# A change to a kernel

A Trainium2 kernel in raw Bass. Each change is traced through the code before it is run; then its result is given, and at the end why.

## The inputs

From the reference program:

~~~python
D_MODEL = 1024
BATCH = 1
SEQ = 128
DEPTH = 2
DEC_BATCH = 1
DEC_SEQ = 512
PAST_LEN = 128
GRID_W = 64
HEAD_DIM = 64
BLOCK = 128
ROPE_THETA = 10000.0
RET_HEADS = 4
RET_WIDTH = RET_HEADS * HEAD_DIM
GQA_HEADS = 4
GQA_KV_HEADS = 2
GQA_WIDTH = GQA_HEADS * HEAD_DIM
SSD_HEADS = 4
SSD_HEAD_DIM = 64
SSD_INNER = SSD_HEADS * SSD_HEAD_DIM
SSD_GROUPS = 2
SSD_STATE = 128
SSD_CONV = 3
SSD_CONV_DIM = SSD_INNER + 2 * SSD_GROUPS * SSD_STATE
SWA_HEADS = 4
SWA_KV_HEADS = 2
SWA_WIDTH = SWA_HEADS * HEAD_DIM
WINDOW = 128
MIX_WIDTH = RET_WIDTH + GQA_WIDTH + SSD_INNER + SWA_WIDTH
D_FF = -(-(8 * D_MODEL) // (3 * 256)) * 256
IN_SPLITS = (RET_WIDTH, RET_WIDTH, RET_WIDTH, RET_WIDTH,
             GQA_WIDTH, GQA_KV_HEADS * HEAD_DIM, GQA_KV_HEADS * HEAD_DIM,
             SSD_INNER, SSD_CONV_DIM, 2 * SSD_HEADS,
             SWA_WIDTH, SWA_KV_HEADS * HEAD_DIM, SWA_KV_HEADS * HEAD_DIM)
IN_WIDTH = sum(IN_SPLITS)
ALPHA = (2.0 * DEPTH) ** 0.25
~~~

The reference program's inputs, by name, type and shape:

~~~text
x_prompt: float32 [1, 128, 1024]
x_sample: float32 [1, 512, 1024]
cache_gqa_k: float32 [1, 2, 128, 2, 64]
cache_gqa_v: float32 [1, 2, 128, 2, 64]
cache_swa_k: float32 [1, 2, 128, 2, 64]
cache_swa_v: float32 [1, 2, 128, 2, 64]
state_ret: float32 [1, 2, 2, 4, 64, 64]
state_ssd: float32 [1, 2, 2, 4, 64, 128]
c: float32 [1, 1024]
c_ctx: float32 [1024]
ada_w: float32 [2, 1024, 6144]
ada_b: float32 [2, 6144]
w_in: float32 [2, 1024, 3080]
ret_decay: float32 [2, 2, 4]
ret_gn_g: float32 [2, 256]
gqa_q_norm: float32 [2, 64]
gqa_k_norm: float32 [2, 64]
ssd_conv_w: float32 [2, 3, 768]
ssd_conv_b: float32 [2, 768]
ssd_dt_bias: float32 [2, 2, 4]
ssd_a_log: float32 [2, 2, 4]
ssd_d: float32 [2, 4]
ssd_norm_g: float32 [2, 256]
swa_sink: float32 [2, 4]
w_out: float32 [2, 1024, 1024]
ln1_g: float32 [2, 1024]
ln1_b: float32 [2, 1024]
w_ffn_in: float32 [2, 1024, 5632]
w_ffn_out: float32 [2, 2816, 1024]
ln2_g: float32 [2, 1024]
ln2_b: float32 [2, 1024]
~~~

## The kernel

This version passes the check below. Parts that the changes do not touch are left out, as marked.

~~~python
from contextlib import ExitStack
import numpy as np
import concourse.bass as bass
from concourse import mybir
F32 = mybir.dt.float32
F32R = mybir.dt.float32r
ACT = mybir.ActivationFunctionType
ALU = mybir.AluOpType
AX = mybir.AxisListType.X
DM, DEPTH, HD, P = 1024, 2, 64, 128
CTX, LAT = 128, 512
TOK = CTX + LAT
NT = TOK // P
LT = LAT // P
CT = LT
KD = DM // P
HALF = TOK // 2
GRID_W = 64
# ... lines 19 to 22 left out
NMOD = 6 * DM // P
# ... lines 24 to 27 left out
IN_SLABS = [("x", [(1792, 2048)], False), ("b", [(2048, 2304)], False), ("c", [(2304, 2560)], False),
            ("z", [(1536, 1792), (2560, 2568)], True), ("wq", [(2568, 2824)], True), ("wkv", [(2824, 3080)], True),
            ("gq", [(1024, 1280)], True), ("gkv", [(1280, 1536)], True), ("rq", [(0, 256)], False),
# ... lines 31 to 37 stand in the diff
    GROUPS_BEFORE.append(GROUPS_BEFORE[-1] + (NT if _tok else 4))
K_OUT = NIN
K_FF = [K_OUT + KD]
K_DN = []
# ... lines 42 to 51 left out
CONST_COLS = _n
# ... lines 53 to 69 left out
    rows, cols = (n // GRID_W).astype(np.float32), (n % GRID_W).astype(np.float32)
# ... lines 71 to 80 left out
def build(nc, x_prompt, x_sample, cache_gqa_k, cache_gqa_v, cache_swa_k, cache_swa_v, state_ret, state_ssd,
# ... lines 82 to 89 left out
    def at(offset, name, cols, dt=F32, rows=P):
        assert name not in names and offset + cols * 4 <= room, (name, offset + cols * 4, room)
        names.add(name)
        return nc.alloc_sbuf_tensor_at(name, [rows, cols], dt, offset=offset)
    def fixed(name, cols, dt=F32, rows=P):
        nonlocal base
        t = at(base, name, cols, dt, rows)
        base += cols * 4 + 31 & ~31
        return t
    cst = fixed("cst", CONST_COLS)
    h_hi = fixed("h_hi", KD * TOK, F32R)[:].rearrange("p (k t) -> p k t", k=KD)
    h_lo = fixed("h_lo", KD * TOK, F32R)[:].rearrange("p (k t) -> p k t", k=KD)
# ... lines 102 to 110 stand in the diff
    norm_g = fixed("norm_g", 256)
    gn_g = fixed("gn_g", 256)
    ck = [fixed(f"ck{i}", P) for i in range(2)]
    s0 = fixed("s0", 256)[:].rearrange("p (r j e) -> p r j e", r=2, j=2)
    decay = fixed("decay", 12)
    dec = fixed("dec", 5 * 12)[:].rearrange("p (i n) -> p i n", i=5)
    kdec = fixed("kdec", 8)
    dec513 = fixed("dec513", 2)
# ... lines 119 to 121 left out
    sink = fixed("sink", 4)
    nsink = fixed("nsink", 4)
    arena = base
    def region(start):
        here = [arena + start]
        def put(name, cols, dt=F32, rows=P):
            t = at(here[0], name, cols, dt, rows)[:]
            here[0] += cols * 4 + 31 & ~31
            return t
        return put, here
# ... lines 132 to 138 left out
    PAD = TOK + 4
    CON = LAT + 2
    r1, at1 = region(after0)
    xbc_in = r1("xbc_in", 6 * PAD).rearrange("p (m t) -> p m t", m=6)
# ... lines 143 to 146 left out
    at_xb = at1[0] - arena
    xb = r1("xb", NT * 512).rearrange("p (t c) -> p t c", t=NT)
# ... lines 149 to 154 stand in the diff
    yi = r1("yi", 512)
    small = r1("small", 20 * 40).rearrange("p (i c) -> p i c", i=20)
    r2, _ = region(after0)
# ... lines 158 to 160 left out
    r2, _ = region(at_xb)
# ... lines 162 to 171 left out
    after3 = at3[0] - arena
# ... lines 173 to 183 left out
    r4b, _ = region(0)
    rsq = r4b("rsq", NT * 256).rearrange("p (t c) -> p t c", t=NT)
    rstat = r4b("rstat", 4 * 20).rearrange("p (i c) -> p i c", i=4)
    r4c, _ = region(0)
    toep_b = r4c("toep_b", GRID)
    r4d, _ = region(NT * 384 * 4 + 6 * P * 4)
# ... lines 190 to 192 left out
    r7, _ = region(after3 + 27136 + 512)
# ... lines 194 to 196 left out
    r8, _ = region(after0)
# ... lines 198 to 200 left out
    ln_at = x_at - 2 * DM * 4
    x = at(arena + x_at, "x", NT * DM)[:].rearrange("p (t d) -> p t d", t=NT)
    ln_gb = at(arena + ln_at, "ln_gb", 2 * DM)[:].rearrange("p (i d) -> p i d", i=2)
    r5, at5 = region(0)
    NP = max(FF_PARTS)
    a_hi = r5("a_hi", NP * TOK, F32R).rearrange("p (k t) -> p k t", k=NP)
    a_lo = r5("a_lo", NP * TOK, F32R).rearrange("p (k t) -> p k t", k=NP)
# ... lines 208 to 216 stand in the diff
    ln_r = r6("ln_r", 3 * NT).rearrange("p (i t) -> p i t", i=3)
    assert at6[0] - arena <= ln_at, (at6[0] - arena, ln_at)
# ... lines 219 to 221 left out
    ident, ones, upper, lower = k_("ident"), k_("ones"), k_("upper"), k_("lower")
    ps = ctx.enter_context(nc.psum_tensor("ps", [P, 8 * 512], F32))[:]
    bank = [ps[:, 512 * b:512 * (b + 1)] for b in range(8)]
    sems = {}
    def sem(name):
        sems[name] = ctx.enter_context(nc.semaphore(name))
        return sems[name]
    start_in = sem("start_in")
    params_in = sem("params_in")
    x_spilled = sem("x_spilled")
# ... lines 232 to 238 stand in the diff
    params_turned = sem("params_turned")
    params_ready = sem("params_ready")
    cond_ready = sem("cond_ready")
    mod_ready = sem("mod_ready")
# ... lines 243 to 248 left out
    conv_mid = sem("conv_mid")
# ... lines 250 to 275 left out
    mix_ready = sem("mix_ready")
# ... lines 277 to 291 left out
    ret_d = sem("ret_dve")
    ret_a = sem("ret_act")
# ... lines 294 to 302 left out
    back_done = sem("back_done")
    back_ready = sem("back_ready")
    back_turned = sem("back_turned")
    res_added = sem("res_added")
# ... lines 307 to 310 left out
    gate_done = sem("gate_done")
    up_done = sem("up_done")
    silu_ready = sem("silu_ready")
    act_ready = sem("act_ready")
    ahi_ready = sem("ahi_ready")
    alo_ready = sem("alo_ready")
    out_sent = sem("out_sent")
    dve_step = sem("dve_step")
    act_step = sem("act_step")
    pool_step = sem("pool_step")
# ... lines 321 to 337 stand in the diff
    nc.all_engine_barrier(sems_to_clear=range(numbers[0], numbers[-1] + 1))
    with nc.Block() as block:
        @block.sync
        def _(sp):
            n_param = [0]
            def param(out, in_):
                sp.dma_start(out, in_).then_inc(params_in, 16)
# ... lines 345 to 365 stand in the diff
            for h in range(4, 6):
                param(qk_gain[:, h * HD:(h + 1) * HD], lrow(gqa_k_norm).to_broadcast([P, HD]))
            param(norm_g[:], lrow(ssd_norm_g).to_broadcast([P, 256]))
# ... lines 369 to 378 left out
            for i, (kc, vc, v) in enumerate(((cache_swa_k, cache_swa_v, w_v), (cache_gqa_k, cache_gqa_v, g_v))):
                param(ck[i][:], kc[0, bass.ds(l, 1)].rearrange("l s h d -> s (l h d)"))
                param(v[:, 5, :], vc[0, bass.ds(l, 1)].rearrange("l s h d -> s (l h d)"))
            sr = state_ret[0].rearrange("l r (j g) d e -> g l d (r j) e", g=2)
# ... lines 383 to 409 stand in the diff
                    sp.dma_start(ln_gb[:, 0, :], lrow(ln1_g).to_broadcast([P, DM])).then_inc(ln_in[0], 16)
                    sp.dma_start(ln_gb[:, 1, :], lrow(ln1_b).to_broadcast([P, DM])).then_inc(ln_in[0], 16)
            up_v = w_ffn_in.rearrange("l (k p) (u c) -> p (l k) u c", p=P, u=2)
            dn_v = w_ffn_out.rearrange("l (k p) c -> p (l k) c", p=P)
            first_ff = 0
            for part, nf in enumerate(FF_PARTS):
                with sp.Fori(0, (nf) // 2) as pair:
                    i = pair * 2
                    for b in range(2):
                        sp.wait_ge(lo_ready, i + (K_FF[part] + b - 1))
                        dst = raw[b][:, 0:KD * 2 * P].rearrange("p (k u c) -> p k u c", k=KD, u=2)
                        for u in range(2):
# ... lines 422 to 427 stand in the diff
                    sp.dma_start(ln_gb[:, 1, :], lrow(ln2_b).to_broadcast([P, DM])).then_inc(ln_in[1], 16)
                with sp.Fori(0, (KD) // 2) as pair:
                    m = pair * 2
                    for b in range(2):
                        sp.wait_ge(lo_ready, m + (K_DN[part] + b - 1))
                        sp.dma_start(slab(raw[b], nf, P),
                                     dn_v[:, bass.ds(l * NFF + first_ff, nf), bass.ds(m * P + b * P, P)]
# ... lines 435 to 441 stand in the diff
                elif any(K_FF[i] <= q < K_DN[i] for i in range(len(FF_PARTS))):
                    total += 32
# ... lines 444 to 455 left out
        def slab_read(eng, k):
            if k < NIN:
                return eng.wait_ge(in_done, GROUPS_BEFORE[k + 1])
            if k < K_FF[0]:
                return eng.wait_ge(back_done, 2 * (k - K_OUT + 1) + START)
# ... lines 461 to 478 left out
        def split_lo(eng, k, i=None):
            n, b = slab_size(k), k % 2
            eng.wait_ge(hi_ready, k + 1 if i is None else i + (k + 1))
            eng.tensor_tensor(w_lo[b][:, 0:n], raw[b][:, 0:n], w_hi[b][:, 0:n].bitcast(F32),
                              ALU.subtract).then_inc(lo_ready, 1)
# ... lines 484 to 495 left out
        NI = len(items)
        @block.tensor
        def _(pe):
            freed = {}
            def take(b, by, value):
                if b in freed:
                    pe.wait_ge(*freed[b])
# ... lines 503 to 520 stand in the diff
                for k in range(KD):
                    i = n * KD + k
# ... lines 523 to 526 left out
                    pe.transpose(bank[6 + k % 2][:, 0:P], source(CT, k), ident).then_inc(fm_turned, 1)
# ... lines 528 to 531 left out
            def three(out, a_h, a_l, b_h, b_l, first, last):
                pe.matmul(out, a_h, b_h, start=first, stop=False)
                pe.matmul(out, a_h, b_l, start=False, stop=False)
                return pe.matmul(out, a_l, b_h, start=False, stop=last)
            def project(k):
# ... lines 537 to 539 left out
                pe.wait_ge(lo_ready, k + 1)
# ... lines 541 to 552 left out
                else:
                    for m in range(2):
                        for n in range(2):
                            take(g % 4, in_out, g + 1)
                            for q in range(KD):
                                cols, mc = slice(n * HALF, (n + 1) * HALF), slice(m * P, (m + 1) * P)
# ... lines 559 to 561 left out
                            g += 1
# ... lines 563 to 568 stand in the diff
            for m in range(4):
                take(4 + m, st_ready, m + 1)
# ... lines 571 to 665 left out
                    masked = [(tiles.index(o), m) for o, m in ((t - 1, "before"), (t + 1, "after"))
                              if name == "w" and t != CT and o in tiles]
# ... lines 668 to 754 left out
            mixes = [mix_r, mix_g, mix_s, mix_w]
# ... lines 756 to 778 stand in the diff
            pe.wait_ge(h_ready, 3 * KD)
            first_ff = 0
            for part, nf in enumerate(FF_PARTS):
                k0 = K_FF[part]
                with pe.Fori(0, (nf) // 2) as pair:
                    i = pair * 2
                    for b in range(2):
                        wh = w_hi[b][:, 0:KD * 2 * P].rearrange("p (k u c) -> p k u c", k=KD, u=2)
                        wl = w_lo[b][:, 0:KD * 2 * P].rearrange("p (k u c) -> p k u c", k=KD, u=2)
                        pe.wait_ge(lo_ready, i + (k0 + b + 1))
                        f = first_ff + b
                        for u in range(2):
                            for half in range(2):
                                pe.wait_ge(silu_ready if u == 0 else act_ready, i * 2 + (2 * f + 1 + half))
                                for q in range(KD):
                                    cols = slice(half * HALF, (half + 1) * HALF)
# ... lines 795 to 803 stand in the diff
                return ac.activation(out, in_, func, **kw)
# ... lines 805 to 815 stand in the diff
                    i, b = n * KD + k, k % 2
# ... lines 817 to 819 left out
                    if shift is None:
                        act(hmid[:, b, 0:LAT], bank[4 + b])
                        act(hmid[:, b, LAT:TOK], bank[6 + b][:, 0:P]).then_inc(fm_mid, 1)
                    else:
                        act(hmid[:, b, 0:LAT], bank[4 + b], ACT.Identity,
# ... lines 825 to 830 stand in the diff
            tok_out = {"z": None, "wq": w_qk[:, :, 0:256], "gq": g_qk[:, :, 0:256], "rv": r_v, "rg": r_g}
            def leave(k):
                name, _, tok = IN_SLABS[k]
# ... lines 834 to 852 left out
                for m in range(2):
                    for half in range(2):
                        b = bank[g % 4]
                        ac.wait_ge(in_done, g + 1)
                        if name in ("rq", "rk"):
                            dst = (rqT if name == "rq" else rkT)[:, m, half * HALF:(half + 1) * HALF]
# ... lines 859 to 867 left out
                        g += 1
# ... lines 869 to 880 stand in the diff
                        act(xbc[:, m, 0:CON + P], xbc[:, m, 0:CON + P], ACT.Silu).then_inc(conv_out, 1)
                    act(small[:, 9, 0:8], a_log[:], ACT.Exp)
                    ac.wait_ge(sp_d, 1)
                    act(small[:, 3, :], small[:, 2, :], ACT.Exp, scale=-1.0).then_inc(sp_a, 1)
                if k == 4:
                    ac.wait_ge(sp_d, 2)
                    act(small[:, 5, :], small[:, 4, :], ACT.Ln).then_inc(sp_a, 1)
            ac.wait_ge(decays_dve, 1)
            for n, i in enumerate((10, 11, 12)):
                act(small[:, 13 + n, :], small[:, i, :], ACT.Exp).then_inc(decays_act, 1)
            for n in range(2 * NT):
# ... lines 892 to 894 left out
                act(seg, bank[1 + n % 2], ACT.Exp).then_inc(seg_exp, 1)
# ... lines 896 to 963 left out
            def come_back(n, k0, gate):
                def one(i, j, k):
# ... lines 966 to 972 left out
                    act(gates[:, b:b + 1, :] if i is not None else gates[:, b, :], tile).then_inc(gates_ready, 1)
                    ready = n * KD + j + 1
                    ac.wait_ge(gates_ready, ready if i is None else i + ready)
                    for half in range(2):
                        need = 2 * (n * KD + j) + half + 1
                        ac.wait_ge(back_done, need + START if i is None else i * 2 + (need + START))
# ... lines 979 to 981 left out
                        else:
                            act(back[:, b, HALF:LAT], src[:, 0:LAT - HALF], ACT.Copy, scale=gates[:, b, 0:1])
# ... lines 984 to 989 stand in the diff
                        one(i, j, k0 + j)
                for j in range(KD - 2, KD):
                    one(None, j, k0 + j)
            def layer_norm(n):
                ac.wait_ge(ln_d, 2 * n + 1)
                act(ln_r[:, 1, :], ln_r[:, 0, :], ACT.Ln).then_inc(ln_a, 1)
                ac.wait_ge(ln_a, 3 * n + 1)
                act(ln_r[:, 1, :], ln_r[:, 1, :], ACT.Exp, scale=-0.5).then_inc(ln_a, 1)
                ac.wait_ge(ln_d, 2 * n + 2)
                for t in range(NT):
                    last = act(x[:, t, :], x[:, t, :], ACT.Identity, scale=ln_r[:, 1, t:t + 1],
                               bias=ln_r[:, 2, t:t + 1])
# ... lines 1002 to 1007 stand in the diff
                def one(i, j, k):
                    if i is None:
# ... lines 1010 to 1015 left out
                    for half in range(2):
                        cols = slice(half * HALF, (half + 1) * HALF)
                        ac.wait_ge(gate_done, at_(2 * f + half + 1))
                        act(sg[:, b, cols], bank[half][:, 0:HALF], ACT.Silu).then_inc(silu_ready, 1)
# ... lines 1020 to 1032 left out
        def _(ve):
            steps = [0]
            def step(ins):
                steps[0] += 1
                ins.then_inc(dve_step, 1)
                ve.wait_ge(dve_step, steps[0])
            def tt(out, a, b, op=ALU.mult):
                return ve.tensor_tensor(out, a, b, op)
            def ts(out, a, s1, s2, op0, op1=ALU.bypass):
                return ve.tensor_scalar(out, a, s1, s2, op0, op1)
            def wide(ap, n):
                return ap.unsqueeze(len(ap.shape)).to_broadcast(list(ap.shape) + [n])
# ... lines 1045 to 1069 stand in the diff
                    i, b = n * KD + k, k % 2
                    ve.wait_ge(fm_mid, i + 1)
                    step(ve.tensor_copy(h_hi[:, k, :], hmid[:, b, :]))
# ... lines 1073 to 1089 stand in the diff
                    step(tt(z.rearrange("p (t c) -> p t c", c=8), dt_in.rearrange("p (t c) -> p t c", c=8),
                            dt_bias[:].unsqueeze(1).to_broadcast([P, NT, 8]), ALU.add))
                    ve.scalar_tensor_tensor(az, z, -1.0, z, ALU.mult, ALU.max).then_inc(sp_d, 1)
                if k == 4:
                    ve.wait_ge(sp_a, 1)
                    ts(u, t_, 1.0, None, ALU.add).then_inc(sp_d, 1)
                    ve.wait_ge(sp_d, 2)
                if k == 5:
# ... lines 1098 to 1103 left out
                    step(ve.scalar_tensor_tensor(small[:, 8, :], z, 0.0, small[:, 6, :], ALU.max, ALU.add))
                    ve.scalar_tensor_tensor(small[:, 0, :].rearrange("p (t c) -> p t c", c=8),
# ... lines 1106 to 1111 stand in the diff
                               bank[4 + m].rearrange("p (t c) -> p t c", t=LT)).then_inc(st_ready, 1)
            ve.wait_ge(ssd_turned, 5)
# ... lines 1114 to 1124 left out
            tt(small[:, 12, :], small[:, 11, :], small[:, 10, :], ALU.subtract).then_inc(decays_dve, 1)
# ... lines 1126 to 1141 left out
            for t in range(NT):
# ... lines 1143 to 1159 left out
                if t < CT:
# ... lines 1161 to 1163 left out
                    tt(mix_s[:, t, :], mix_s[:, t, :], yi[:, 256:512], ALU.add).then_inc(y_out, 1)
# ... lines 1165 to 1172 left out
            ts(small[:, 16, 0:NT], small[:, 16, 0:NT], 1.0 / 256, 1e-6, ALU.mult, ALU.add).then_inc(ssd_gated, 1)
            ve.wait_ge(rms_act, 2)
            step(tt(mix_s, mix_s, wide(small[:, 18, 0:NT], 256)))
# ... lines 1176 to 1187 stand in the diff
            for kind in range(2):
                for j in range(3):
                    ve.wait_ge(qk_turned, 4 * kind + j + 1)
                    ve.tensor_copy(qkT[:, j, 0:LAT], bank[4 + j]).then_inc(qk_ready, 1)
                ve.wait_ge(qk_turned, 4 * kind + 4)
                ve.tensor_copy(qkT[:, :, LAT:TOK], bank[7][:, 0:3 * P].rearrange("p (j t) -> p j t", j=3))
                ve.tensor_copy(qkT[:, 2, TOK:TOK + P], bank[7][:, 3 * P:4 * P]).then_inc(qk_ready, 1)
# ... lines 1195 to 1296 left out
            def layer_norm(n, added):
# ... lines 1298 to 1314 left out
                for t in range(NT):
                    tt(x[:, t, :], x[:, t, :], ln_gb[:, 1, :], ALU.add).then_inc(ln_out, 1)
# ... lines 1317 to 1321 left out
            for part, nf in enumerate(FF_PARTS):
                def one(i, j, k):
# ... lines 1324 to 1327 left out
                    for half in range(2):
                        cols = slice(half * HALF, (half + 1) * HALF)
                        ve.wait_ge(silu_ready, at_(2 * f + half + 3))
                        ve.wait_ge(up_done, at_(2 * f + half + 1 + START))
                        tt(act_[:, b, cols], sg[:, b, cols], bank[2 + half][:, 0:HALF]).then_inc(act_ready, 1)
                    ve.wait_ge(act_ready, at_(2 * f + 4))
                    hi, lo = ((a[:, j, :] if i is None else a[:, bass.ds(i + j, 1), :].rearrange("p o t -> p (o t)"))
                              for a in (a_hi, a_lo))
# ... lines 1336 to 1348 stand in the diff
        @block.gpsimd
        def _(po):
            steps = [0]
            def step(ins):
                steps[0] += 1
                ins.then_inc(pool_step, 1)
                po.wait_ge(pool_step, steps[0])
            def tt(out, a, b, op=ALU.mult):
                return po.tensor_tensor(out, a, b, op)
            def wide(ap, n):
                return ap.unsqueeze(len(ap.shape)).to_broadcast(list(ap.shape) + [n])
# ... lines 1360 to 1426 left out
        def _(sp):
            sp.dma_start(y_sample[0].rearrange("(t p) d -> p t d", p=P), x[:, 0:LT, :]).then_inc(y_sent, 16)
            sp.dma_start(y_prompt[0], x[:, CT, :]).then_inc(y_sent, 16)
            sp.wait_ge(y_sent, 32)
# ... lines 1431 to 1448 left out
~~~

## The check

Each version is built for the chip and then run in the instruction-level simulator with its race detector on. The run must end, and the outputs must be finite and agree with the reference within bounds. A version can fail by a data race, a semaphore race, a deadlock, NaN or inf, wrong values, a read of memory that it has not written, or a refusal by the build. The simulator fills memory that was never written with NaN and refuses most reads of bytes that still belong to an earlier tile.

## Change 1, to the kernel above

~~~diff
--- before.py
+++ after.py
@@ -31,7 +31,9 @@
             ("rk", [(256, 512)], False), ("rv", [(512, 768)], True), ("rg", [(768, 1024)], True)]
 NIN = len(IN_SLABS)
 FF_PARTS = [8, 8, 6]
-NADA = NMOD // 2
+ADA_FIRST = KD
+ADA_IN = 3 * KD // 2
+ADA_GATE = KD // 2
 RAW_COLS = KD * 264
 GROUPS_BEFORE = [0]
 for _, _, _tok in IN_SLABS:
@@ -102,9 +104,10 @@
     raw = [fixed(f"raw{i}", RAW_COLS)[:] for i in range(2)]
     w_hi = [fixed(f"w_hi{i}", RAW_COLS, F32R)[:] for i in range(2)]
     w_lo = [fixed(f"w_lo{i}", RAW_COLS, F32R)[:] for i in range(2)]
-    prow = fixed("prow", P, rows=88)
-    pcol = fixed("pcol", 88)
+    prow = fixed("prow", P, rows=72)
+    pcol = fixed("pcol", 72)
     cond = fixed("cond", 16)
+    mod_next = fixed("mod_next", 2 * KD * 2)[:].rearrange("p (m c) -> p m c", c=2)
     gates = fixed("gates", 4)[:].rearrange("p (b c) -> p b c", b=2)
     mod = fixed("mod", NMOD * 2)[:].rearrange("p (m c) -> p m c", c=2)
     qk_gain = fixed("qk_gain", 384)
@@ -149,6 +152,7 @@
     hst = r1("hst", 2 * LT * 256).rearrange("p (r s c) -> p r s c", r=2, s=LT)
     dam = r1("dam", 2 * 512).rearrange("p (b c) -> p b c", b=2)
     seg = r1("seg", 512)
+    ada_in_slot = [at(arena + o, f"ada_in_slot{i}", KD * 256)[:] for i, o in enumerate((70144, 78336))]
     at_sm = at1[0] - arena
     sm = r1("sm", 512).rearrange("p (r c) -> p r c", r=2)
     pr = r1("pr", 2 * 512).rearrange("p (r c) -> p r c", r=2)
@@ -208,9 +212,11 @@
     sg = r5("sg", 2 * TOK).rearrange("p (b t) -> p b t", b=2)
     act_ = r5("act_", 2 * TOK).rearrange("p (b t) -> p b t", b=2)
     assert at5[0] - arena <= ln_at
+    ada_ff_slot = at(at5[0] + 2 * TOK * 4, "ada_ff_slot", KD * 256)[:]
     back = r5("back", 2 * TOK).rearrange("p (b t) -> p b t", b=2)
-    r6, at6 = region(after3)
-    assert at5[0] <= at6[0]
+    r6, at6 = region(ln_at - (2 * TOK + NT * 12 + NT * 2 + 3 * NT) * 4 - 128 & ~31)
+    assert at5[0] + KD * 256 * 4 <= at6[0] and arena + after3 <= at6[0], (at5[0] - arena, at6[0] - arena)
+    first_slab = [at(arena + i * KD * 256 * 4, f"first_slab{i}", KD * 256)[:] for i in range(ADA_FIRST)]
     hmid = r6("hmid", 2 * TOK).rearrange("p (b t) -> p b t", b=2)
     ln_st = r6("ln_st", NT * 12).rearrange("p (t c) -> p t c", t=NT)
     ln_mv = r6("ln_mv", NT * 2).rearrange("p (t c) -> p t c", t=NT)
@@ -232,7 +238,9 @@
     x_back = sem("x_back")
     ln_in = [sem("ln1_in"), sem("ln2_in")]
     raw_in = [sem("raw_in0"), sem("raw_in1")]
+    ada_in = [sem("ada_in0"), sem("ada_in1"), sem("ada_in_ff")]
     ada_used = sem("ada_used")
+    prow_in = sem("prow_in")
     hi_ready = sem("hi_ready")
     lo_ready = sem("lo_ready")
     sst_sent = sem("sst_sent")
@@ -321,17 +329,51 @@
     y_sent = sem("y_sent")
     numbers = sorted(s.num for s in sems.values())
     assert numbers[-1] - numbers[0] == len(numbers) - 1
+    crow = prow[0:16, :]
+    ada_v = ada_w.rearrange("l (k p) c -> p (l k) c", p=P)
     with nc.Block() as block:
         @block.sync
         def _(sp):
-            sp.dma_start(cst[:], consts).then_inc(start_in, 16)
+            sp.dma_start(cst[:, 0:P], consts[:, 0:P]).then_inc(prow_in, 16)
+            sp.dma_start(prow[0:8, :], c[0].rearrange("(k p) -> k p", p=P)).then_inc(prow_in, 16)
+            sp.dma_start(prow[8:16, :], c_ctx.rearrange("(k p) -> k p", p=P)).then_inc(prow_in, 16)
+            for i in range(ADA_FIRST):
+                sp.dma_start(first_slab[i].rearrange("p (k c) -> p k c", k=KD),
+                             ada_v[:, 0:KD, i * 256:(i + 1) * 256]).then_inc(ada_in[0], 16)
             sp.dma_start(x[:, 0:LT, :], x_sample[0].rearrange("(t p) d -> p t d", p=P)).then_inc(start_in, 16)
             sp.dma_start(x[:, CT, :], x_prompt[0]).then_inc(start_in, 16)
+            sp.dma_start(cst[:, P:CONST_COLS], consts[:, P:CONST_COLS]).then_inc(start_in, 16)
             sp.wait_ge(start_in, 48)
+        @block.tensor
+        def _(pe):
+            pe.wait_ge(prow_in, 48)
+            pe.transpose(bank[5][:, 0:16], crow, ident[0:16, 0:16]).then_inc(params_turned, 1)
+            pe.wait_ge(cond_ready, 1)
+            pe.wait_ge(ada_in[0], 16 * ADA_FIRST)
+            for i in range(ADA_FIRST):
+                w = first_slab[i].rearrange("p (k c) -> p k c", k=KD)
+                for mm in range(2):
+                    m = 2 * i + mm
+                    for k in range(KD):
+                        last = pe.matmul(bank[6][:, 2 * m:2 * m + 2], w[:, k, mm * P:(mm + 1) * P],
+                                         cond[:, k:16:KD], start=k == 0, stop=k == KD - 1)
+            last.then_inc(ada_used, 1)
+        @block.scalar
+        def _(ac):
+            ac.wait_ge(params_turned, 1)
+            ac.activation(cond[:], bank[5][:, 0:16], ACT.Silu).then_inc(cond_ready, 1)
+        @block.vector
+        def _(ve):
+            ve.wait_ge(ada_used, 1)
+            ve.tensor_copy(mod_next, bank[6][:, 0:4 * KD].rearrange("p (m c) -> p m c", c=2)).then_inc(mod_ready, 1)
+            ve.wait_ge(mod_ready, 1)
     def slab(t, nk, cols):
         return t[:, 0:nk * cols].rearrange("p (k c) -> p k c", k=nk)
     START = 1
-    PARAM_DMAS = 26
+    NEXT = DEPTH - 1
+    assert DEPTH == 2
+    ADA_BESIDE = [ADA_IN, ADA_IN + ADA_GATE, ADA_IN + ADA_GATE + KD // 2]
+    PARAM_DMAS = 21
     SENDS = 5
     layer_loop = nc.Fori(0, DEPTH)
     l = layer_loop.__enter__()
@@ -345,21 +387,31 @@
                 n_param[0] += 1
             def lrow(a):
                 return a[bass.ds(l, 1), :]
-            param(prow[0:8, :], c[0].rearrange("(k p) -> k p", p=P))
-            param(prow[8:16, :], c_ctx.rearrange("(k p) -> k p", p=P))
-            param(prow[16:64, :], ada_b.rearrange("l (k p) -> (l k) p", p=P)[bass.ds(l * NMOD, NMOD), :])
-            param(prow[64:82, :], ssd_conv_w.rearrange("l k (m p) -> (l k m) p", p=P)[bass.ds(l * 18, 18), :])
-            param(prow[82:88, :], ssd_conv_b.rearrange("l (m p) -> (l m) p", p=P)[bass.ds(l * 6, 6), :])
-            ada_v = ada_w.rearrange("l (k p) c -> p (l k) c", p=P)
-            def load(s, out, in_, owner, value, first=True):
-                if value > 0 and first:
-                    sp.wait_ge(owner, value)
-                sp.dma_start(out, in_).then_inc(raw_in[s % 2], 16)
-            def load_ada(s):
-                load(s, slab(raw[s % 2], KD, 256), ada_v[:, bass.ds(l * KD, KD), s * 256:(s + 1) * 256],
-                     ada_used, s - 1)
-            load_ada(0)
-            load_ada(1)
+            def load(k, out, in_, first=True):
+                if k >= 2 and first:
+                    sp.wait_ge(lo_ready, k - 1)
+                sp.dma_start(out, in_).then_inc(raw_in[k % 2], 16)
+            in_v = w_in.rearrange("l (k p) c -> p (l k) c", p=P)
+            def load_in(k):
+                parts = IN_SLABS[k][1]
+                at_col, width = 0, sum(b - a for a, b in parts)
+                for n, (a, b) in enumerate(parts):
+                    load(k, slab(raw[k % 2], KD, width)[:, :, at_col:at_col + b - a],
+                         in_v[:, bass.ds(l * KD, KD), a:b], first=n == 0)
+                    at_col += b - a
+            def load_ada(a):
+                if a >= 2:
+                    sp.wait_ge(ada_used, a - 1)
+                m = 2 * KD + 2 * a
+                sp.dma_start(slab(ada_in_slot[a % 2], KD, 256),
+                             ada_v[:, bass.ds(l * KD, KD), m * P:(m + 2) * P]).then_inc(ada_in[a % 2], 16)
+            def turned_param(out, in_):
+                sp.dma_start(out, in_).then_inc(prow_in, 16)
+            turned_param(prow[0:48, :], ada_b.rearrange("l (k p) -> (l k) p", p=P)[bass.ds(l * NMOD, NMOD), :])
+            turned_param(prow[48:66, :], ssd_conv_w.rearrange("l k (m p) -> (l k m) p", p=P)[bass.ds(l * 18, 18), :])
+            turned_param(prow[66:72, :], ssd_conv_b.rearrange("l (m p) -> (l m) p", p=P)[bass.ds(l * 6, 6), :])
+            load_in(0)
+            load_in(1)
             sp.dma_start(x_hold, x.rearrange("p t d -> p (t d)")).then_inc(x_spilled, 16)
             for h in range(4):
                 param(qk_gain[:, h * HD:(h + 1) * HD], lrow(gqa_q_norm).to_broadcast([P, HD]))
@@ -383,27 +435,23 @@
             for g in range(2):
                 param(s0[g * HD:(g + 1) * HD], sr[g, bass.ds(l, 1)].rearrange("l d n e -> d (l n) e"))
             assert n_param[0] == PARAM_DMAS, n_param
-            for s in range(2, NADA):
-                load_ada(s)
-            in_v = w_in.rearrange("l (k p) c -> p (l k) c", p=P)
-            for k, (_, parts, _tok) in enumerate(IN_SLABS):
-                s, at_col, width = NADA + k, 0, sum(b - a for a, b in parts)
-                for n, (a, b) in enumerate(parts):
-                    load(s, slab(raw[s % 2], KD, width)[:, :, at_col:at_col + b - a],
-                         in_v[:, bass.ds(l * KD, KD), a:b], lo_ready if k >= 2 else ada_used,
-                         k - 1 if k >= 2 else s - 1, first=n == 0)
-                    at_col += b - a
-                if k == 2:
+            for k in range(NIN):
+                if k >= 2:
+                    load_in(k)
+                if k == 0:
                     sp.wait_ge(x_spilled, 16)
                     sp.wait_ge(h_ready, KD)
+                if k == 2:
                     sp.dma_start(hrow.rearrange("p (r g n) -> p r g n", r=2, g=2),
                                  state_ssd[0, bass.ds(l, 1)].rearrange("l r (g h) p n -> (l h p) r g n", g=2)
                                  ).then_inc(ssd_rows, 16)
+                if k == 8:
+                    sp.wait_ge(mix_ready, 1)
+                load_ada(k)
             out_v = w_out.rearrange("l (k p) c -> p (l k) c", p=P)
             for m in range(KD):
                 k = K_OUT + m
-                load(NADA + k, slab(raw[k % 2], KD, P), out_v[:, bass.ds(l * KD, KD), m * P:(m + 1) * P],
-                     lo_ready, k - 1)
+                load(k, slab(raw[k % 2], KD, P), out_v[:, bass.ds(l * KD, KD), m * P:(m + 1) * P])
                 if m == 1:
                     sp.wait_ge(h_ready, 2 * KD)
                     sp.dma_start(x.rearrange("p t d -> p (t d)"), x_hold).then_inc(x_back, 16)
@@ -422,6 +470,17 @@
                             sp.dma_start(dst[:, :, u, :],
                                          up_v[:, bass.ds(l * KD, KD), u, bass.ds(i * P + (first_ff + b) * P, P)]
                                          ).then_inc(raw_in[b], 16)
+                    sp.wait_ge(ada_used, pair + ADA_BESIDE[part])
+                    if part == 0:
+                        rows, col = bass.ds(l * KD, KD), bass.ds(i * P + 5 * KD * P, 256)
+                    else:
+                        rows, col = slice(NEXT * KD, (NEXT + 1) * KD), bass.ds(i * P + (part - 1) * KD * P, 256)
+                    sp.dma_start(slab(ada_ff_slot, KD, 256), ada_v[:, rows, col]).then_inc(ada_in[2], 16)
+                if part == 2:
+                    sp.wait_ge(ada_used, ADA_BESIDE[part] + nf // 2)
+                    sp.dma_start(slab(ada_ff_slot, KD, 256),
+                                 ada_v[:, NEXT * KD:(NEXT + 1) * KD, 2 * KD * P - 256:2 * KD * P]
+                                 ).then_inc(ada_in[2], 16)
                 if part == 0:
                     sp.wait_ge(ln_out, NT)
                     sp.dma_start(ln_gb[:, 0, :], lrow(ln2_g).to_broadcast([P, DM])).then_inc(ln_in[1], 16)
@@ -435,7 +494,7 @@
                                      ).then_inc(raw_in[b], 16)
                 first_ff += nf
         def raw_count(k):
-            total = 16 * (NADA // 2)
+            total = 0
             for q in range(k % 2, k + 1, 2):
                 if q < NIN:
                     total += 16 * len(IN_SLABS[q][1])
@@ -503,18 +562,14 @@
                 freed[b] = (by, value)
             pe.sem_inc(back_done, START)
             pe.sem_inc(up_done, START)
-            pe.wait_ge(params_in, 16 * PARAM_DMAS)
-            take(4, params_ready, 1)
-            pe.transpose(bank[4][:, 0:88], prow[:], ident[0:88, 0:88]).then_inc(params_turned, 1)
-            pe.wait_ge(cond_ready, 1)
-            take(5, mod_ready, 1)
-            for s in range(NADA):
-                pe.wait_ge(raw_in[s % 2], 16 * (s // 2 + 1))
-                w = slab(raw[s % 2], KD, 256)
+            pe.wait_ge(prow_in, 48)
+            take(3, params_ready, 1)
+            pe.transpose(bank[3][:, 0:72], prow[:], ident[0:72, 0:72]).then_inc(params_turned, 1)
+            def modulate(slot):
+                w = slab(slot, KD, 256)
                 for mm in range(2):
-                    m = 2 * s + mm
                     for k in range(KD):
-                        last = pe.matmul(bank[5][:, 2 * m:2 * m + 2], w[:, k, mm * P:(mm + 1) * P],
+                        last = pe.matmul(bank[6][:, 2 * mm:2 * mm + 2], w[:, k, mm * P:(mm + 1) * P],
                                          cond[:, k:16:KD], start=k == 0, stop=k == KD - 1)
                 last.then_inc(ada_used, 1)
             def to_features(n, source):
@@ -563,6 +618,9 @@
             def project_all(ks):
                 for k in ks:
                     project(k)
+                    pe.wait_ge(ada_in[k % 2], 16 * (k // 2 + 1))
+                    take(6, mod_ready, k + 2)
+                    modulate(ada_in_slot[k % 2])
             project_all(range(0, 8))
             pe.wait_ge(conv_out, 4)
             pe.wait_ge(ssd_rows, 16)
@@ -756,23 +814,42 @@
             pe.wait_ge(mix_ready, 4)
             to_features(1, lambda t, k: mixes[k // 2][:, t, (k % 2) * P:(k % 2 + 1) * P])
             pe.wait_ge(h_ready, 2 * KD)
-            def back_product(n, k0, nk, src_h, src_l):
-                with pe.Fori(0, (KD) // 2) as pair:
+            def back_product(n, k0, nk, src_h, src_l, last_operand=None):
+                def group(i, j, half):
+                    b = j % 2
+                    wh, wl = slab(w_hi[b], nk, P), slab(w_lo[b], nk, P)
+                    if half == 0:
+                        pe.wait_ge(lo_ready, k0 + j + 1 if i is None else i + (k0 + j + 1))
+                    cols = slice(half * HALF, (half + 1) * HALF)
+                    for q in range(nk):
+                        if last_operand and i is None and j == half == 0 and q == nk - 1:
+                            pe.wait_ge(*last_operand)
+                        last = three(bank[2 * b + half][:, 0:HALF], wh[:, q, :], wl[:, q, :],
+                                     src_h[:, q, cols], src_l[:, q, cols], q == 0, q == nk - 1)
+                    last.then_inc(back_done, 1)
+                def turn_back(i, j):
+                    ready, free = 2 * (n * KD + j + 1), n * KD + j + START
+                    pe.wait_ge(back_ready, ready if i is None else i * 2 + ready)
+                    pe.wait_ge(res_added, free if i is None else i + free)
+                    for t in range(LT):
+                        pe.transpose(bank[4][:, t * P:(t + 1) * P], back[:, j % 2, t * P:(t + 1) * P], ident)
+                    pe.transpose(bank[5][:, 0:P], back[:, j % 2, LAT:TOK], ident).then_inc(back_turned, 1)
+                group(None, 0, 0)
+                group(None, 0, 1)
+                if n == len(FF_PARTS):
+                    pe.wait_ge(ada_in[2], 16 * (ADA_GATE + ADA_FIRST))
+                    pe.wait_ge(mod_ready, ADA_IN + ADA_GATE + ADA_FIRST + 1)
+                    modulate(ada_ff_slot)
+                with pe.Fori(0, KD // 2 - 1) as pair:
                     i = pair * 2
-                    for b in range(2):
-                        wh, wl = slab(w_hi[b], nk, P), slab(w_lo[b], nk, P)
-                        pe.wait_ge(lo_ready, i + (k0 + b + 1))
-                        for half in range(2):
-                            cols = slice(half * HALF, (half + 1) * HALF)
-                            for q in range(nk):
-                                last = three(bank[2 * b + half][:, 0:HALF], wh[:, q, :], wl[:, q, :],
-                                             src_h[:, q, cols], src_l[:, q, cols], q == 0, q == nk - 1)
-                            last.then_inc(back_done, 1)
-                        pe.wait_ge(back_ready, i * 2 + 2 * (n * KD + b + 1))
-                        pe.wait_ge(res_added, i + (n * KD + b + START))
-                        for t in range(LT):
-                            pe.transpose(bank[4][:, t * P:(t + 1) * P], back[:, b, t * P:(t + 1) * P], ident)
-                        pe.transpose(bank[5][:, 0:P], back[:, b, LAT:TOK], ident).then_inc(back_turned, 1)
+                    for j in (1, 2):
+                        group(i, j, 0)
+                        turn_back(i, j - 1)
+                        group(i, j, 1)
+                group(None, KD - 1, 0)
+                turn_back(None, KD - 2)
+                group(None, KD - 1, 1)
+                turn_back(None, KD - 1)
             back_product(0, K_OUT, KD, h_hi, h_lo)
             pe.wait_ge(ln_out, NT)
             to_features(2, x_tile)
@@ -795,9 +872,13 @@
                                     last = three(bank[2 * u + half][:, 0:HALF], wh[:, q, u, :], wl[:, q, u, :],
                                                  h_hi[:, q, cols], h_lo[:, q, cols], q == 0, q == KD - 1)
                                 last.then_inc(gate_done if u == 0 else up_done, 1)
+                    pe.wait_ge(ada_in[2], pair * 16 + 16 * (ADA_BESIDE[part] - ADA_IN + 1))
+                    pe.wait_ge(mod_ready, pair + (ADA_BESIDE[part] + (1 if part == 0 else 2)))
+                    modulate(ada_ff_slot)
                 first_ff += nf
-                pe.wait_ge(alo_ready, first_ff)
-                back_product(part + 1, K_DN[part], nf, a_hi, a_lo)
+                pe.wait_ge(silu_ready, 2 * first_ff + 1)
+                pe.wait_ge(alo_ready, first_ff - 1)
+                back_product(part + 1, K_DN[part], nf, a_hi, a_lo, (alo_ready, first_ff))
         @block.scalar
         def _(ac):
             def act(out, in_, func=ACT.Copy, **kw):
@@ -805,11 +886,6 @@
             def send(out, in_):
                 ac.dma_start(out, in_).then_inc(out_sent, 16)
             ac.sem_inc(silu_ready, 2)
-            ac.wait_ge(params_ready, 1)
-            act(cond[:], pcol[:, 0:16], ACT.Silu).then_inc(cond_ready, 1)
-            act(dec[:, 0, :], decay[:], ACT.Exp).then_inc(ret_a, 1)
-            ac.wait_ge(ret_d, 1)
-            act(dec[:, 2, :], dec[:, 1, :], ACT.Ln).then_inc(ret_a, 1)
             split_hi(ac, 0)
             def middle(n, shift, scale):
                 for k in range(KD):
@@ -825,6 +901,11 @@
                             scale=mod[:, scale + k, 0:1], bias=mod[:, shift + k, 0:1])
                         act(hmid[:, b, LAT:TOK], bank[6 + b][:, 0:P], ACT.Identity,
                             scale=mod[:, scale + k, 1:2], bias=mod[:, shift + k, 1:2]).then_inc(fm_mid, 1)
+            def log_gamma():
+                ac.wait_ge(params_in, 16 * PARAM_DMAS)
+                act(dec[:, 0, :], decay[:], ACT.Exp).then_inc(ret_a, 1)
+                ac.wait_ge(ret_d, 1)
+                act(dec[:, 2, :], dec[:, 1, :], ACT.Ln).then_inc(ret_a, 1)
             ac.wait_ge(mod_ready, 1)
             middle(0, 0, KD)
             ac.wait_ge(x_spilled, 16)
@@ -869,12 +950,14 @@
             for k in range(8):
                 split_hi(ac, k + 1)
                 leave(k)
+                if k == 0:
+                    log_gamma()
                 if k == 2:
                     ac.wait_ge(pool_pads, 1)
                     ac.wait_ge(in_out, GROUPS_BEFORE[3])
                     for m in range(6):
                         act(xbc[:, m, 0:CON + P], xbc_in[:, m, 1:CON + P + 1], ACT.Identity,
-                            scale=pcol[:, 64 + 6 + m:64 + 7 + m], bias=pcol[:, 82 + m:83 + m]).then_inc(conv_mid, 1)
+                            scale=pcol[:, 48 + 6 + m:48 + 7 + m], bias=pcol[:, 66 + m:67 + m]).then_inc(conv_mid, 1)
                 if k == 3:
                     for m in range(6):
                         ac.wait_ge(conv_acc, m + 1)
@@ -984,6 +1067,7 @@
                             last = act(back[:, b, LAT:TOK], src[:, LAT - HALF:HALF], ACT.Copy, scale=gates[:, b, 1:2])
                         last.then_inc(back_ready, 1)
                 slab_read(ac, k0 - 1)
+                ac.wait_ge(mod_ready, 1 + KD // 2 if n == 0 else 2 + ADA_IN + ADA_GATE)
                 with ac.Fori(0, (KD - 2) // 2) as pair:
                     i = pair * 2
                     for j in range(2):
@@ -1002,6 +1086,7 @@
                 last.then_inc(ln_a, 1)
             come_back(0, K_OUT, 16)
             layer_norm(0)
+            ac.wait_ge(mod_ready, 1 + ADA_IN)
             middle(2, 24, 32)
             first_ff = 0
             for part, nf in enumerate(FF_PARTS):
@@ -1045,25 +1130,11 @@
             ve.sem_inc(res_added, START)
             ve.sem_inc(act_ready, 2)
             ve.wait_ge(params_turned, 1)
-            ve.tensor_copy(pcol[:], bank[4][:, 0:88]).then_inc(params_ready, 1)
-            ve.wait_ge(ret_a, 1)
-            ts(dec[:, 1, :], dec[:, 0, :], -1.0, 1.0, ALU.mult, ALU.add).then_inc(ret_d, 1)
-            ve.wait_ge(ret_d, 1)
-            step(ts(dec[:, 3, :], dec[:, 1, :], -1.0, None, ALU.add))
-            step(tt(dec[:, 3, :], dec[:, 3, :], dec[:, 0, :], ALU.add))
-            step(ve.reciprocal(dec[:, 4, :], dec[:, 1, :]))
-            step(tt(dec[:, 3, :], dec[:, 3, :], dec[:, 4, :]))
-            ve.wait_ge(ret_a, 2)
-            step(tt(dec[:, 3, :], dec[:, 2, :], dec[:, 3, :], ALU.subtract))
-            ts(dec[:, 4, :], dec[:, 3, :], -1.0, None, ALU.mult)
-            ts(dec513[:], dec[:, 3, 10:12], LAT + 1.0, None, ALU.mult)
-            ts(nsink[:], sink[:], -1.0, None, ALU.mult).then_inc(ret_d, 1)
-            for b in range(2):
-                ve.wait_ge(raw_in[b], 16 * (NADA // 2))
-            ve.wait_ge(ada_used, NADA)
-            step(tt(mod, bank[5][:, 0:2 * NMOD].rearrange("p (m c) -> p m c", c=2), wide(pcol[:, 16:64], 2), ALU.add))
-            ts(mod[:, 8:16, :], mod[:, 8:16, :], 1.0, None, ALU.add)
-            ts(mod[:, 32:40, :], mod[:, 32:40, :], 1.0, None, ALU.add).then_inc(mod_ready, 1)
+            ve.tensor_copy(pcol[:], bank[3][:, 0:72]).then_inc(params_ready, 1)
+            ve.wait_ge(params_ready, 1)
+            ts(pcol[:, 8:16], pcol[:, 8:16], 1.0, None, ALU.add)
+            step(ts(pcol[:, 32:40], pcol[:, 32:40], 1.0, None, ALU.add))
+            tt(mod[:, 0:16, :], mod_next, wide(pcol[:, 0:16], 2), ALU.add).then_inc(mod_ready, 1)
             split_lo(ve, 0)
             def split_h(n):
                 for k in range(KD):
@@ -1073,17 +1144,39 @@
                     tt(h_lo[:, k, :], hmid[:, b, :], h_hi[:, k, :].bitcast(F32), ALU.subtract).then_inc(h_ready, 1)
             split_h(0)
             ve.wait_ge(x_spilled, 16)
+            def log_gamma():
+                ve.wait_ge(ret_a, 1)
+                ts(dec[:, 1, :], dec[:, 0, :], -1.0, 1.0, ALU.mult, ALU.add).then_inc(ret_d, 1)
+                ve.wait_ge(ret_d, 1)
+                step(ts(dec[:, 3, :], dec[:, 1, :], -1.0, None, ALU.add))
+                step(tt(dec[:, 3, :], dec[:, 3, :], dec[:, 0, :], ALU.add))
+                step(ve.reciprocal(dec[:, 4, :], dec[:, 1, :]))
+                step(tt(dec[:, 3, :], dec[:, 3, :], dec[:, 4, :]))
+                ve.wait_ge(ret_a, 2)
+                step(tt(dec[:, 3, :], dec[:, 2, :], dec[:, 3, :], ALU.subtract))
+                ts(dec[:, 4, :], dec[:, 3, :], -1.0, None, ALU.mult)
+                ts(dec513[:], dec[:, 3, 10:12], LAT + 1.0, None, ALU.mult)
+                ts(nsink[:], sink[:], -1.0, None, ALU.mult).then_inc(ret_d, 1)
+            def modulated(a):
+                m = 2 * KD + 2 * a
+                ve.wait_ge(ada_used, a + 1)
+                tt(mod[:, m:m + 2, :], bank[6][:, 0:4].rearrange("p (m c) -> p m c", c=2),
+                   wide(pcol[:, m:m + 2], 2), ALU.add).then_inc(mod_ready, 1)
             z, az, t_, u, ln_u = (small[:, i, :] for i in (1, 2, 3, 4, 5))
             for k in range(8):
                 split_lo(ve, k + 1)
+                if k > 0:
+                    modulated(k - 1)
+                if k == 0:
+                    log_gamma()
                 if k == 2:
                     ve.wait_ge(pool_pads, 1)
                     for m in range(6):
                         ve.wait_ge(conv_mid, m + 1)
                         acc = xbc[:, m, 0:CON + P]
-                        step(ve.scalar_tensor_tensor(acc, xbc_in[:, m, 0:CON + P], pcol[:, 64 + m:65 + m], acc,
+                        step(ve.scalar_tensor_tensor(acc, xbc_in[:, m, 0:CON + P], pcol[:, 48 + m:49 + m], acc,
                                                      ALU.mult, ALU.add))
-                        ve.scalar_tensor_tensor(acc, xbc_in[:, m, 2:CON + P + 2], pcol[:, 76 + m:77 + m], acc,
+                        ve.scalar_tensor_tensor(acc, xbc_in[:, m, 2:CON + P + 2], pcol[:, 60 + m:61 + m], acc,
                                                 ALU.mult, ALU.add).then_inc(conv_acc, 1)
                 if k == 3:
                     ve.wait_ge(in_out, GROUPS_BEFORE[4])
@@ -1106,6 +1199,7 @@
                                             small[:, 8, :].rearrange("p (t c) -> p t c", c=8), -1.0,
                                             small[:, 9, 0:8].unsqueeze(1).to_broadcast([P, NT, 8]),
                                             ALU.mult, ALU.mult).then_inc(dt_ready, 1)
+            modulated(7)
             for m in range(4):
                 ve.wait_ge(ssd_turned, m + 1)
                 ve.tensor_copy(xb[:, 0:LT, m * P:(m + 1) * P],
@@ -1176,12 +1270,15 @@
             tt(mix_s, mix_s, norm_g[:].unsqueeze(1).to_broadcast([P, NT, 256])).then_inc(mix_ready, 1)
             for k in range(8, NIN):
                 split_lo(ve, k + 1)
+                if k > 8:
+                    modulated(k - 1)
                 if k == 8:
                     flat = g_qk.rearrange("p t c -> p (t c)").rearrange("p (n d) -> p n d", d=HD)
                     step(tt(gsq, g_qk, g_qk))
                     step(ve.tensor_reduce(g_st[:, 0, :], gsq.rearrange("p t c -> p (t c)").rearrange(
                         "p (n d) -> p n d", d=HD), AX, ALU.add))
                     ts(g_st[:, 0, :], g_st[:, 0, :], 1.0 / HD, 1e-6, ALU.mult, ALU.add).then_inc(g_rms, 1)
+            modulated(NIN - 1)
             ve.wait_ge(g_rms, 3)
             step(tt(flat, flat, wide(g_st[:, 2, :], HD)))
             tt(g_qk, g_qk, qk_gain[:].unsqueeze(1).to_broadcast([P, NT, 384])).then_inc(g_normed, 1)
@@ -1336,13 +1433,30 @@
                     ts(hi, act_[:, b, :], 1.0, None, ALU.mult).then_inc(ahi_ready, 1)
                     ve.wait_ge(ahi_ready, f + 1 if i is None else i + (f + 1))
                     tt(lo, act_[:, b, :], hi.bitcast(F32), ALU.subtract).then_inc(alo_ready, 1)
+                def modulated(pair, m):
+                    used = ADA_BESIDE[part] + 1
+                    ve.wait_ge(ada_used, pair + used if m is None else m // 2 + used)
+                    col = bass.ds(pair * 2, 2) if m is None else slice(m, m + 2)
+                    dst = mod[:, 5 * KD:6 * KD, :] if part == 0 else mod_next[:, (part - 1) * KD:part * KD, :]
+                    ts(dst[:, col, :], bank[6][:, 0:4].rearrange("p (m c) -> p m c", c=2), 1.0, None, ALU.mult
+                       ).then_inc(mod_ready, 1)
                 with ve.Fori(0, (nf - 2) // 2) as pair:
                     i = pair * 2
                     for j in range(2):
                         one(i, j, K_FF[part] + j)
+                    modulated(pair, None)
                 for j in range(nf - 2, nf):
                     one(None, j, K_FF[part] + j)
+                modulated(None, nf - 2)
+                if part == 0:
+                    ve.wait_ge(mod_ready, 1 + ADA_IN + ADA_GATE)
+                    tt(mod[:, 5 * KD:6 * KD, :], mod[:, 5 * KD:6 * KD, :], wide(pcol[:, 5 * KD:6 * KD], 2), ALU.add
+                       ).then_inc(mod_ready, 1)
                 first_ff += nf
+                if part == 2:
+                    ve.wait_ge(ada_used, ADA_IN + ADA_GATE + ADA_FIRST)
+                    ve.tensor_copy(mod_next[:, 2 * KD - 2:2 * KD, :], bank[6][:, 0:4].rearrange(
+                        "p (m c) -> p m c", c=2)).then_inc(mod_ready, 1)
                 add_back(part + 1, K_DN[part], ALPHA if part == 0 else 1.0)
             layer_norm(1, KD * (1 + len(FF_PARTS)))
             ve.wait_ge(ln_out, 2 * NT)
~~~

### Trace

1. Hunks in order.
 - NADA goes; ADA_FIRST=8, ADA_IN=12, ADA_GATE=4.
 - prow and pcol shrink to 72; mod_next is fixed (128 bytes).
 - Two ada_in_slot at arena+70144 and +78336, 8192 bytes each; ada_ff_slot after sg/act_/back; r6 moves below ln_at; first_slab 0..7 at arena+0..65536.
 - Semaphores ada_in[0..2] and prow_in are new.
 - The start block computes cond and layer 0's first 16 modulation columns.
 - SP: turned params on prow_in, load_in, load_ada per slab, ada_ff_slot loads beside FF; raw_count starts at 0.
 - PE: params turn in bank 3, modulate in bank 6, back_product skewed, alo_ready wait split.
 - ACT: log_gamma moves into k==0; new mod_ready waits; pcol indices move.
 - DVE: pcol from bank 3, mod from mod_next, log_gamma, modulated in both phases.

2. Space. a_hi and a_lo take 20480 each, sg and act_ 5120 each, so at5 is arena+51200 before back. ada_ff_slot sits at 51200+5120=56320 to 64512, directly past back. r6 starts at (ln_at-5460-128)&~31 and holds 5120+256+64+64=5504 bytes, which ends below ln_at. The assert requires 64512 ≤ at6, hence ln_at exceeds 70000 and x starts above 78000. first_slab ends at 65536, so the start block's x load does not touch it. Fixed memory grows by 128-64=64 bytes. The total and after3 are left out.

3. Start block. prow_in collects three DMAs, 48, and PE waits for 48. The transpose writes `bank[5][:, 0:16]`; ACT writes cond after params_turned 1; PE waits cond_ready 1 and ada_in[0] 128, the full total of eight DMAs, so partial completions cannot fool it. Each group of eight matmuls closes before the next starts in bank 6. DVE copies 32 columns after ada_used. Only the first P columns of cst are present then; whether ident lies there is decided in omitted layout lines. cond columns k and 8+k are c and c_ctx, matching `cond[:, k:16:KD]`. SP waits start_in 48. The loop's barrier clears everything with no DMA outstanding.

4. Parameters. Five leave params_in (26-5=21); three go to prow_in and two are done once. pcol rows: ada_b 0:48, conv_w 48:66, conv_b 66:72. Conv reads use 48+m, 54+m, 60+m and 66+m: consistent. PE no longer waits for params_in. Which reader could be early? ACT waits 16*21 before Exp(decay), DVE follows by ret_a, and PE reaches SSD after `pe.wait_ge(conv_out, 4)`, which ACT produces after log_gamma. Pool's own reads are left out.

5. Modulation values. pcol 8:16 and 32:40 receive +1 before use, and the in-order second op is waited by step. mod 0:16 = mod_next + pcol. load_ada(a) fetches m=16+2a, for a=0..11 covering 16..39; part 0 of FF covers 40..47 with `5 * KD * P`. Scale column 32 carries its +1. Part 1 writes mod_next 0:8, part 2 writes 8:14 over three pairs, and the tail writes 14:16. All 16 columns have a writer before the next layer.

6. Projection counters. mod_ready is 1 after mod 0:16. After project(k), `take(6, mod_ready, k + 2)` marks bank 6 free when modulated(k) has made mod_ready k+2. k=0: waits the earlier owner. k=1: waits mod_ready 2. DVE runs modulated(k-1) after split_lo(k+1), with modulated(7) before SSD and modulated(11) after the second loop. SP: load_ada(2) waits ada_used 1, load_ada(7) waits 6, load_ada(11) waits 10. Each slot's former reader is finished, and two of these DMAs are never in flight on one ada_in semaphore, the hazard the Trainium skill's DMA page warns of.

7. Could `sp.wait_ge(mix_ready, 1)` at k=8 block? load_in(8) is issued before it. DVE needs split_lo(8) at k=7, then SSD and the first mix_ready; split_lo(9) comes after that increment. PE needs only slabs 0..7 before SSD. No circle.

8. Slot overlays. ada_in_slot may lie over x and hmid; SP waits x_spilled 16 and h_ready 8 before load_ada(0). ACT's SSD writers from the Exp of `small` rows 10, 11 and 12 on start after decays_dve, itself after modulated(7), which requires ada_used 8. The restore of x follows h_ready 16, after PE's last projection modulate. The addresses of omitted SSD and attention buffers cannot be compared.

9. FF counters. Entering: ada_used 12, mod_ready 13.
 - Part 0 pair 0: SP waits ada_used 12, PE waits ada_in[2] 16 and mod_ready 13. Pair 3: 15, 64, 16. DVE ends at 17, adds bias, 18.
 - Part 1 pair 0: SP 16, PE 16*5 and 18. Pair 3 ends at ada_used 20, mod_ready 22.
 - Part 2 pair 0: 20, 16*9, 22; pair 2: 22, 16*11, 24; it ends at 23 and 25.
 - Tail: SP waits 23, PE waits 192 and 25, DVE waits 24.
 Everything agrees. ACT's come_back needs 5 for n=0 and 18 later, both reached.

10. Does SP's ada_used 23 before the down slabs hang? PE's pair 2 modulate needs mod_ready 24, from DVE's Fori pair 1, which precedes one(None,4). Its up product of the last f needs act_ready of f-1 only. So ada_used 23 arrives even if DVE already sits at the first down slab's split. The circle stays open.

11. ada_ff_slot's first write follows lo_ready near 20 and the earlier h_ready 16 wait, so the mixes are consumed. It does not touch back, a_hi or hmid. Whether outgoing state DMAs read that area is decided in lines not printed.

12. Skewed back_product. Orders: (0,0),(0,1), then for i=0: (1,0), turn 0, (1,1), (2,0), turn 1, (2,1); i=4 gives 5 and 6; then (7,0), turn 6, (7,1), turn 7. Group 2 overwrites banks 0 and 1 after turn 0 waited back_ready 2(nKD+1). Group 3 overwrites bank 2 after turn 1's wait. back[j%2] is rewritten by ACT for j+2 only after back_done of (j+2,0), behind turn j in PE order, and the PSUM/TensorE pages say matmuls complete in program order. Bank 4 and 5 reuse waits res_added nKD+j+1, as required.

13. New order dependency: turn j now stands after group(j+1,0), which needs lo_ready of j+1. DVE must split j+1 before waiting on slab j's transposes, and for that it needs ACT's split of j+1. The printed loops all call split(k+1) first; add_back's body is omitted, so this is not settled by printed lines.

14. Entry from FF. silu_ready starts at 2; the last f's half 0 gives 2*first_ff+1, which frees bank 0. Chunks up to nk-2 need alo_ready first_ff-1. The last chunk waits alo_ready first_ff at q==nk-1 of group (0,0), before half 1 touches bank 1, and before banks 2 and 3. Sound.

15. Bank 3 for params: take(3) records params_ready, so the later project take waits for DVE's copy. Bank 6 in FF starts after h_ready 24, so ACT has left it.

16. Weighing: no fault appears in printed lines. The riskiest access is PE's early group on bank 0 with a_lo incomplete, closed by `pe.wait_ge(*last_operand)`. What remains is the fixed slot addresses over unprinted buffers, and add_back's order. A pass is forecast.

Verdict before the run: it passes the check (chance of passing: 77 in 100).

### Result

The version passed the check.

## Why change 1 passed

A near version failed with a data race:

~~~text
PsumBankConflict: PSUM bank conflict (core 0): PE WRITE(ps) and the earlier Activation READ(ps) both use PSUM bank 0, partitions 0-31, and nothing orders them: the earlier instruction is Activation instruction #321 and engine PE is only synchronized with Activation instructions through #320.
Prior Instruction I-6299 : ACT Activation wait:S[gate_done]>=15 out=[dt.float32@sg_134_set+640:[[1280, 128], [1, 320]]] in=[dt.float32@ps_set:[[4096, 128], [1, 320]], 0, 1, 0] func=ActivationFunctionType.Silu  update:S[silu_ready]++1
[cut]
~~~

From that version to this one:

~~~diff
--- before.py
+++ after.py
@@ -877,4 +877,5 @@
                     modulate(ada_ff_slot)
                 first_ff += nf
+                pe.wait_ge(silu_ready, 2 * first_ff + 1)
                 pe.wait_ge(alo_ready, first_ff - 1)
                 back_product(part + 1, K_DN[part], nf, a_hi, a_lo, (alo_ready, first_ff))
~~~

The tight place is PE's entry into the down product. The new `pe.wait_ge(alo_ready, first_ff - 1)` lets group (0,0) write bank 0 before the last feed-forward tile is finished. ACT's Silu for that tile still reads bank 0.

The near version's message shows this. The wait `gate_done>=15` is 2·7+0+1, so f=7, half 0, of part 0. `sg_134_set+640` is buffer 1. PE was ordered only through Activation #320, and the Silu is #321. In that version only `alo_ready` ≥ 7 stood here, and that count covers tiles up to f=6.

The one differing line, `pe.wait_ge(silu_ready, 2 * first_ff + 1)`, waits for 17. That is the initial 2, plus 14 increments for f=0..6, plus this read's own.

Bank 1 and banks 2 and 3 are written only after `pe.wait_ge(*last_operand)`, which is `alo_ready` ≥ 8. DVE reaches that count after its `silu_ready` waits and its own bank reads. In the earlier kernel, `pe.wait_ge(alo_ready, first_ff)` before the product covered all four banks.

The rule is in the message and on the Trainium skill's page "PSUM — Partial Sum Buffer": two engines on one bank and quadrant must be ordered. That page also says the chip raises an error instead of stalling. The near version on a chip: not run.

The trace in hindsight. The forecast was right. Step 14 decided it: it counts `silu_ready` to `2*first_ff+1`, says this "frees bank 0", and places `alo_ready` `first_ff` before bank 1 and banks 2 and 3. Step 16 names the same early group but credits its safety to `pe.wait_ge(*last_operand)`. That line guards the last a_lo chunk, and step 14 already gives the guard for the bank.

Steps 2, 3, 4, 8, 11 and 13 lean on left-out lines: the space total, where ident lies in cst, Pool's reads, the buffers under the fixed slots, the state DMAs, and the body of `add_back`. The pass settles these for the simulator only.

To carry over. When a wait on an operand counter is lowered so that a matmul group can start earlier, list each PSUM bank that the old count also freed, and find for each a wait that covers the last reader before the first write to that bank.
